# Gated delta-rule and softmax-attention layer with gated branches and norms

A Trainium2 kernel in Tile, and a series of changes to it. Each change is traced through the code, then its result is given.

The kernel projects 256 tokens through `w_in`, runs a gated delta-rule branch and a softmax-attention branch, and merges them through `w_branch_a`, `w_branch_b` and `w_out`. TensorE multiplies F32R operands split into `hi` and `lo` parts into the PSUM pools `acc` and `aux`; ScalarE and VectorE split, gate and evacuate, and DMAs bring weights and shuffle blocks through DRAM tiles. Side work is written as generators in queues such as `gq`, `vq` and `aq`; each `tick()` inside a projection lowers a queue's wait by 0.5 and runs the front generator when the wait is used up, so the code order follows from tick counts. Most large SBUF tiles share single-slot tags of `big`. The scheduler derives the semaphore waits between conflicting tile accesses from those accesses, may reorder unpinned work, and keeps instructions passed to `pin` in program order.

## The inputs

The reference program's inputs, by name, type and shape:

~~~text
x: float32 [1, 256, 2048]
pre_norm_w: float32 [1, 2048]
w_in: float32 [1, 2048, 12304]
conv_w: float32 [1, 4, 3072]
a_log: float32 [1, 8]
dt_bias: float32 [1, 8]
gdn_norm_w: float32 [1, 128]
w_branch_a: float32 [1, 1024, 2048]
w_branch_b: float32 [1, 1024, 2048]
w_out: float32 [1, 2048, 2048]
post_norm_w: float32 [1, 2048]
~~~

## The kernel

This version passes the check below. Parts that the changes do not touch are left out, as marked.

~~~python
from contextlib import ExitStack
import concourse.bass as bass
import concourse.tile as tile
from concourse import mybir
from concourse.masks import make_identity
from concourse._compat import with_exitstack
F32 = mybir.dt.float32
F32R = mybir.dt.float32r
BF16 = mybir.dt.bfloat16
AF = mybir.ActivationFunctionType
ALU = mybir.AluOpType
AX = mybir.AxisListType
P = 128
EPS = 1e-6
NEG = -1e30
WARM = 2
WARM2 = 1
STATS = 1, 2, 4, 5
PG_WAIT = 3.5
PGT_WAIT = 1
D_WAIT = 6.5
SC_WAIT = 4
T_WAIT = (5, 4, 4, 4)
M_WAIT = 2
W_WAIT = 5
L_WAIT = 4.5
LC_WAIT = 5.5
INV = (0.6, 2)
SLOW = 8
V_WAIT1 = 3
V_WAIT2 = 5
SV_WAIT = 1
OS_WAIT = 3
A_WAIT1 = 1.5
A_WAIT2 = 1.5
A_WAIT3 = 5
A_WAIT4 = 1
G_WAIT = 1.5
ORDER = (
    "q0 mv0 zg0 q1 kq2 kq3 zg1 v0 v1 v2 ga0 zm0 zm1 mv1 v3 mk0 mk1 mk2 mk3 ga1 ga2 ua0 ua1"
).split()
class Halves:
    def __init__(self, *halves):
        self.halves = halves
    def __getitem__(self, i):
        p, k, *rest = i
        n = self.halves[0].shape[1]
        first = k.start if isinstance(k, slice) else k
        o = first // n * n
        k = slice(k.start - o, k.stop - o) if isinstance(k, slice) else k - o
        return self.halves[first // n][(p, k, *rest)]
class Queue:
    def __init__(self):
        self.items = []
        self.wait = 0.0
    def add(self, gen):
        self.items.append(gen)
    def tick(self):
        self.wait -= 0.5
        while self.items and self.wait <= 1e-6:
            try:
                self.wait += next(self.items[0])
            except StopIteration:
                self.items.pop(0)
        if not self.items:
            self.wait = 0.0
    def drain(self):
        while self.items:
            self.tick()
@with_exitstack
# ... lines 71 to 85 left out
):
    nc = tc.nc
    B, S, D = x.shape
    NT = S // P
    KT = D // P
    H = a_log.shape[1]
    HD = gdn_norm_w.shape[1]
    GW = H * HD
    NTAP = conv_w.shape[1]
    assert B == 1 and NT == 2 and HD == P and H == 8
    xf = x.rearrange("b s d -> (b s) d")
    of = out.rearrange("b s d -> (b s) d")
# ... lines 98 to 101 left out
    CQ, CK, CV, CZ = 0, GW, 2 * GW, 3 * GW
    CMQ = 4 * GW + 2 * H
    CMK, CMV, CMZ = CMQ + GW, CMQ + 2 * GW, CMQ + 3 * GW
    CGA = CMQ + 4 * GW
    CGB = CGA + D
    cst = ctx.enter_context(tc.tile_pool(name="cst", bufs=1))
    big = ctx.enter_context(tc.tile_pool(name="big", bufs=1))
    wraw = ctx.enter_context(tc.tile_pool(name="wraw", bufs=3))
    wspl = ctx.enter_context(tc.tile_pool(name="wspl", bufs=3))
    wk = ctx.enter_context(tc.tile_pool(name="wk", bufs=2))
    dram = ctx.enter_context(tc.tile_pool(name="dram", bufs=1, space=bass.MemoryType.DRAM))
    early = ExitStack()
    wf = early.enter_context(tc.tile_pool(name="wf", bufs=8))
    acc = ctx.enter_context(tc.tile_pool(name="acc", bufs=4, space=bass.MemoryType.PSUM))
    aux = ctx.enter_context(tc.tile_pool(name="aux", bufs=4, space=bass.MemoryType.PSUM))
    def acc_tile(name):
        return acc.tile([P, 512], F32, tag="acc", name=name)
    def aux_tile(name):
        return aux.tile([P, 512], F32, tag="aux", name=name)
    gq, vq, mq = Queue(), Queue(), Queue()
    aq, bq = Queue(), Queue()
    after = [0]
    extra = []
    held = []
    def tick():
        after[0] -= 0.5
        for q in (gq, vq, mq, *(() if held else (aq, bq)), *extra):
            q.tick()
    pin = tc.keep_in_program_order
    def mm(*args, **kwargs):
        return pin(nc.tensor.matmul(*args, **kwargs))
    def tr(*args):
        return pin(nc.tensor.transpose(*args))
    NCV = 3 * GW // P
    nba = 2 * H
    ZG = (0, 348, 696, GW + nba)
    ZW, ZBA = ZG[3] - ZG[2], GW - ZG[2]
    nrow = cst.tile([KT, P], F32, name="nrow")
    rawk = [big.tile([P, KT // 2, 512], F32, tag=f"g{i}", name=f"rawf_k{i}") for i in range(2)]
    ones = cst.tile([P, P], F32, name="ones")
    nc.vector.memset(ones, 1.0)
    warm = aux_tile("warm")
    for i in range(WARM):
        mm(warm[:, :P], ones, ones, start=True, stop=True)
    pfirst = [acc_tile(f"a_k0_{m}") for m in range(4)]
    zeros = rawk[1][:, KT // 2 - 1]
    nc.vector.memset(zeros, 0.0)
    mm(pfirst[0], ones, zeros, start=True, stop=False)
    nc.scalar.dma_start(rawk[0][:, 0, :P], w_in[:P, CK : CK + P])
    nc.scalar.dma_start(nrow, pre_norm_w.rearrange("o (k p) -> (o k) p", p=P))
    prow = big.tile([P, P], F32, tag="ga", name="prow")
    xall = big.tile([P, NT, D], F32, tag="u1", name="x")
    xs = [xall[:, t, :] for t in range(NT)]
    for c in range(KT // 2):
        for t in range(NT):
            cs = slice(c * 256, (c + 1) * 256)
            nc.sync.dma_start(xs[t][:, cs], xf[t * P : (t + 1) * P, cs])
        for k in range(2 * c, 2 * c + 2):
            c0 = 0 if k else P
            nc.sync.dma_start(rawk[k // 8][:, k % 8, c0:], w_in[k * P : (k + 1) * P, CK + c0 : CK + 512])
    ident = cst.tile([P, P], F32, name="ident")
    make_identity(nc, ident)
    rstd = cst.tile([P, NT], F32, name="rstd")
    epst = cst.tile([P, 1], F32, name="epst")
# ... lines 166 to 170 left out
    adrow = cst.tile([1, nba], F32, name="adrow")
    nc.sync.dma_start(adrow[:, :H], a_log)
    nc.sync.dma_start(adrow[:, H:], dt_bias)
    mask_t = cst.tile([P, P], F32, name="mask_t")
# ... lines 175 to 178 left out
    tri_u = cst.tile([P, P], F32, name="tri_u")
# ... lines 180 to 183 left out
    mask_m = cst.tile([P, 2 * P], F32, name="mask_m")
# ... lines 185 to 194 left out
    xps = [cst.tile([P, NTAP - 1 + S], F32, name=f"xp_{i}") for i in range(3)]
# ... lines 196 to 199 left out
    def split(raw, shape, name):
        splits[0] += 1
        pool = fourth[0] if fourth and splits[0] % 4 == 0 else wspl
        hi = pool.tile(shape, F32R, tag="hi", name=f"hi_{name}")
        lo = pool.tile(shape, F32R, tag="lo", name=f"lo_{name}")
        nc.scalar.copy(hi, raw)
        nc.vector.tensor_tensor(lo, raw, hi.bitcast(F32), op=ALU.subtract)
        return hi, lo
    ncol = cst.tile([P, KT], F32, name="ncol")
    hT = Halves(*(big.tile([P, KT // 2, 2 * S], F32R, tag=f"hT{i}", name=f"hT_{i}") for i in range(2)))
    ssx = cst.tile([P, NT, 4], F32, name="ssx")
    def turn(c):
        pts = [aux_tile(f"hTp_{c}_{i}") for i in range(1 if c else 2)]
        pts = [pts[0][:, :S], pts[-1][:, S:]]
        for k in range(2):
            for t in range(NT):
                f = (2 * c + k) * P
                tr(pts[k][:, t * P : (t + 1) * P], xs[t][:, f : f + P], ident)
        return pts
    def turned(c, pt):
        hi = wspl.tile([P, 2, 512], F32R, tag="hi", name=f"hi_k0_{c}")
        lo = wspl.tile([P, 2, 512], F32R, tag="lo", name=f"lo_k0_{c}")
        for i in range(2):
            k = 2 * c + i
            pr, raw = pt[i], rawk[k // 8][:, k % 8]
            begin = 0 if k else P
            if k == 0:
                pin(nc.scalar.copy(hi[:, i, :P], raw[:, :P]))
                pin(nc.vector.tensor_tensor(lo[:, i, :P], raw[:, :P], hi[:, i, :P].bitcast(F32), op=ALU.subtract))
            pin(nc.scalar.activation(hT[:, k, :S], pr, AF.Copy, scale=ncol[:, k : k + 1]))
            pin(nc.scalar.copy(hi[:, i, begin:], raw[:, begin:]))
            pin(
                nc.vector.scalar_tensor_tensor(
                    hT[:, k, S:], pr, ncol[:, k : k + 1], hT[:, k, :S].bitcast(F32), op0=ALU.mult, op1=ALU.subtract
                )
            )
            pin(
                nc.vector.tensor_tensor(
                    lo[:, i, begin:], raw[:, begin:], hi[:, i, begin:].bitcast(F32), op=ALU.subtract
                )
            )
            parts.append((hi[:, i], lo[:, i]))
    def stats(c):
        cs = slice(c * 512, (c + 1) * 512)
        for t in range(NT):
            j0 = wk.tile([P, 512], BF16, tag="jy", name=f"jx_{c}_{t}")
# ... lines 246 to 253 left out
    nrstd = cst.tile([P, NT], F32, name="nrstd")
    qscale = cst.tile([P, NT], F32, name="qscale")
    dgs = [wf.tile([P, P], F32, tag="f256", name=f"dg_{t}") for t in range(NT)]
    def root():
        pin(nc.scalar.activation(rstd, rstd, AF.Sqrt, bias=epst, scale=1.0 / D))
    def factors():
        pin(nc.vector.reciprocal(rstd, rstd))
        pin(nc.vector.tensor_scalar_mul(nrstd, rstd, -1.0))
        pin(nc.vector.tensor_scalar_mul(qscale, rstd, float(HD) ** -0.5))
        for t in range(NT):
            pin(nc.vector.tensor_scalar_mul(dgs[t], ident, rstd[:, t : t + 1]))
# ... lines 265 to 300 left out
    rrow = cst.tile([P, S], F32, name="rrow")
# ... lines 302 to 305 left out
    pcol = cst.tile([P, P], F32, name="pcol")
# ... lines 307 to 310 left out
    nad = cst.tile([P, nba], F32, name="nad")
    nc.vector.tensor_copy(nad, pcp[:, P : P + nba])
    na, dtb = nad[:, :H], nad[:, H:]
    def proj_t(col, name):
        pts = [acc_tile(f"a_{name}_{m}") for m in range(2)]
        for kb in range(2):
            raw = wraw.tile([P, 8, 256], F32, tag="raw", name=f"raw_{name}_{kb}")
            nc.sync.dma_start(
                raw, w_in[kb * 1024 : (kb + 1) * 1024, col : col + 256].rearrange("(k p) c -> p k c", p=P)
            )
            for m in range(2):
                hi, lo = split(raw[:, :, m * P : (m + 1) * P], [P, 8, P], f"{name}_{kb}_{m}")
                for k0 in range(0, 8, 2):
                    ks = range(k0, k0 + 2)
                    for kk in ks:
                        k = kb * 8 + kk
                        mm(pts[m], hi[:, kk, :], hT[:, k, :], start=(k == 0), stop=False)
                    for kk in ks:
                        k = kb * 8 + kk
                        mm(pts[m][:, :S], lo[:, kk, :], hT[:, k, :S], start=False, stop=(k == KT - 1))
                    if k0 % 4 == 2:
                        tick()
        return pts
    def proj_n(w, col, stat, nk, name, width=512, bank=acc_tile):
        pts = [bank(f"a_{name}_{t}")[:, :width] for t in range(NT)]
        for kb in range(nk // 4):
            raw = wraw.tile([P, 4, width], F32, tag="raw", name=f"raw_{name}_{kb}")
            nc.sync.dma_start(raw, w[kb * 512 : (kb + 1) * 512, col : col + width].rearrange("(k p) c -> p k c", p=P))
            for u in range(2):
                hi, lo = split(raw[:, 2 * u : 2 * u + 2, :], [P, 2, width], f"{name}_{kb}_{u}")
                for kk in range(2):
                    k = kb * 4 + u * 2 + kk
                    for t in range(NT):
                        sh = stat[:, k, t * P : (t + 1) * P]
                        sl = stat[:, k, S + t * P : S + (t + 1) * P]
                        mm(pts[t], sh, hi[:, kk, :], start=(k == 0), stop=False)
                        mm(pts[t], sh, lo[:, kk, :], start=False, stop=False)
                        mm(pts[t], sl, hi[:, kk, :], start=False, stop=(k == nk - 1))
                    tick()
        return pts
    beta = cst.tile([P, NT, H], F32, name="beta")
    gcol = cst.tile([P, NT, H], F32, name="gcol")
    gx = cst.tile([P, H], F32, name="gx")
    dec = big.tile([P, H, 3 * P], F32, tag="u1", name="dec")
# ... lines 355 to 357 left out
    def decays():
        pbt = [pt[:, ZBA:ZW] for pt in pzg]
        zz = cst.tile([P, NT, H], F32, name="zz")
        sp = cst.tile([P, NT, H], F32, name="sp")
# ... lines 362 to 391 left out
        grs = cst.tile([nba, P], F32, name="grs")
        nc.vector.tensor_copy(grs, pgt[0:nba, :P])
        g_d = dram.tile([nba, P], F32, name="g_d")
        nc.gpsimd.dma_start(g_d, grs)
        grow = big.tile([P, NT, H, P], F32, tag="z0", name="grow")
# ... lines 397 to 421 left out
        one = wk.tile([P, 2], F32, tag="mx", name="one")
        pin(nc.vector.memset(one, 1.0))
        identity.append(big.tile([P, 16, 64], F32, tag="tv", name="tv"))
# ... lines 425 to 440 left out
    def halves(pt, name):
        y = wf.tile([P, S], F32, tag="f256", name=f"y_{name}")
        nc.scalar.copy(y, pt[:, S:])
        nc.vector.tensor_tensor(y, pt[:, :S], y, op=ALU.add)
        return y
    def conv_silu(y, m, late=None):
        xp = xps[xpi[0] % 3]
        xpi[0] += 1
# ... lines 449 to 458 left out
    HG = H // 2
    gsl, gvt = [], []
    for g in range(2):
        gt = big.tile([P, HG * 6 * P + NT * HG * P], F32, tag=f"g{g}", name=f"gdn_{g}")
        gsl.append(gt[:, : HG * 6 * P].rearrange("p (h n) -> p h n", h=HG))
        gvt.append(gt[:, HG * 6 * P :].rearrange("p (t h e) -> p t h e", t=NT, h=HG))
    def sl(h):
        return gsl[h // HG][:, h % HG, :]
    def vt(t, h):
        return gvt[h // HG][:, t, h % HG, :]
    nrm = cst.tile([P, 2, NT, H], F32, name="nrm")
    ssk, ssq = nrm[:, 0], nrm[:, 1]
    cj = cst.tile([P, NT, H], F32, name="cj")
    sk = cst.tile([P, NT, H], F32, name="sk")
    ssoo = cst.tile([P, NT, H], F32, name="ssoo")
    fo = cst.tile([P, NT, H], F32, name="fo")
    l_d = dram.tile([4, H, 64, 64], F32, name="l_d")
    t_d = dram.tile([4, H, 64, 64], F32, name="t_d")
    sc_left = [H]
    def score_pair(h, kT, qT):
        kqs = []
        for m in range(2):
            kq = big.tile([P, 2, 2 * S], F32R, tag=("tt", "tw")[m], name=f"kq_{h + m}")
# ... lines 482 to 491 left out
        for m in range(2):
            for t in range(NT):
                i = 2 * m + t
                jq = wk.tile([P, P], BF16, tag="jq", name=f"jq_{h + m}_{t}")
# ... lines 496 to 506 left out
    def scores(h, kq):
# ... lines 508 to 513 left out
        jk = wk.tile([P, P], BF16, tag="jk", name=f"jk_{h}")
# ... lines 515 to 544 left out
    def lazily(make):
        made = []
        def get():
            if not made:
                made.append(make())
            return made[0]
        return get
    def zm_tile():
        assert not decaying
        return big.tile([P, H // 2, NT, 2 * P], F32, tag="z0", name="zm")
    z_tiles = {
        "zg": lazily(lambda: big.tile([P, NT, GW], F32, tag="z2", name="zg")),
# ... lines 557 to 559 left out
    def gate_columns(n, t, c0, c1):
        if n == "zm":
            return zm()[:, c0 // S : c1 // S, t, :]
        return zg()[:, t, c0:c1]
    def silu_out(n, c0, c1, pts):
        for t in range(NT):
            pin(
                nc.scalar.activation(
                    gate_columns(n, t, c0, c1), pts[t][:, : c1 - c0], AF.Silu, scale=rstd[:, t : t + 1]
                )
            )
    def silu_gate(n, c):
        c0, c1 = (ZG[c], ZG[c + 1]) if n == "zg" else (c * 512, (c + 1) * 512)
        silu_out(n, c0, c1, proj_n(w_in, {"zg": CZ, "zm": CMZ}[n] + c0, hT, KT, f"{n}{c}", c1 - c0))
    kTs = [[] for _ in range(H // 2)]
    def keys(p):
        pk = proj_t(CK + 2 * p * P, f"k{2 * p}")
        kTs[p] += [halves(pk[m], f"k{2 * p + m}") for m in range(2)]
        for m in range(2):
            conv_silu(kTs[p][m], H + 2 * p + m)
    def queries(p):
# ... lines 581 to 583 left out
        for m in range(2):
            conv_silu(qTs[m], h + m)
        gq.add(score_pair(h, kTs[p], qTs))
        if p == H // 2 - 1:
            gq.add(inverse())
            gq.add(solve())
    inv = []
    def inverse():
        lc = big.tile([P, 64, 64], F32, tag="u1", name="lc")
        (tv,) = identity
        tw = big.tile([P, 16, 64], F32, tag="tw", name="tw")
        rows = [slice(16 * r, 16 * r + 16) for r in range(4)]
        yield 0.5
        for js in rows:
            nc.gpsimd.dma_start(lc[0:32, js], l_d.rearrange("b h j i -> (b h) j i")[:, js])
        def copy(r, g):
            pin(nc.scalar.copy(lc[32 * g : 32 * g + 32, rows[r]], lc[0:32, rows[r]]))
        yield LC_WAIT
        for g in range(1, 4):
            copy(0, g)
        for j in range(63):
            if j < 48 and j % 16 in (4, 7, 10):
                copy(j // 16 + 1, (j % 16 - 1) // 3)
            n, r = j // 4 + 1, 63 - j
            pin(
                nc.vector.tensor_tensor(
                    tw[:, :n, :r],
                    lc[:, j : j + 1, j + 1 :].to_broadcast([P, n, r]),
                    tv[:, :n, j : j + 1].to_broadcast([P, n, r]),
                    op=ALU.mult,
                )
            )
            pin(nc.vector.tensor_tensor(tv[:, :n, j + 1 :], tv[:, :n, j + 1 :], tw[:, :n, :r], op=ALU.subtract))
            yield INV[after[0] > 0]
        for g in range(4):
            nc.gpsimd.dma_start(
                t_d.rearrange("b h (c g) i -> g (b h) c i", g=4)[g], tv[32 * g : 32 * g + 32]
            )
        while vq.items or v_left[0]:
            yield 0.5
        for t, tag in enumerate(("tt", "tw")):
            tl = big.tile([P, H, P], F32, tag=tag, name=f"inv_{t}")
            inv.append(tl)
            nc.gpsimd.memset(tl[64:P, :, 0:64], 0.0)
            for p_ in range(2):
                ps = slice(p_ * 64, p_ * 64 + 64)
                nc.gpsimd.dma_start(tl[ps, :, ps], t_d[2 * t + p_].rearrange("h c i -> c h i"))
        yield L_WAIT
        lo_, hi_ = slice(0, 64), slice(64, 128)
        tmp = big.tile([P, NT, H, 64], F32, tag="tv", name="tmp")
        def blocks(name):
            pts = [aux_tile(f"{name}_{t}") for t in range(NT)]
            return [pt.rearrange("p (h c) -> p h c", h=H) for pt in pts]
        pb = blocks("tl")
        for t in range(NT):
            for h in range(H):
                tr(pb[t][lo_, h, :], inv[t][lo_, h, 0:64], ident[lo_, lo_])
            nc.scalar.copy(tmp[lo_, t], pb[t][lo_])
        yield SV_WAIT
        pb = blocks("ltl")
        for t in range(NT):
            for h in range(H):
                mm(pb[t][hi_, h, :], sl(h)[lo_, t * 4 * P + 64 : t * 4 * P + 128], tmp[lo_, t, h], start=True, stop=True)
            nc.scalar.copy(tmp[hi_, t], pb[t][hi_])
        yield SV_WAIT
        pb = blocks("tlt")
        for t in range(NT):
            for h in range(H):
                mm(pb[t][lo_, h, :], tmp[hi_, t, h], inv[t][hi_, h, 64:128], start=True, stop=True)
            nc.vector.tensor_scalar_mul(inv[t][lo_, :, 64:128], pb[t][lo_], -1.0)
        yield SV_WAIT
    def moved(blocks, back, name):
        n = blocks.shape[1] // 4
        d = dram.tile([4, P, n], F32, name=f"{name}_d")
        nc.gpsimd.dma_start(d.rearrange("i (r j) x -> (i r) (j x)", j=4), blocks)
        nc.gpsimd.dma_start(back.rearrange("p (i x) -> p i x", i=4), d.rearrange("i k x -> k i x"))
    def v_tok(h, vTs):
        yield V_WAIT1
        tl = big.tile([P, 2, 4 * P], F32, tag="tt", name=f"vx_{h}")
        blocks = tl[:, 0].rearrange("p (j m t c) -> p m t j c", j=4, m=2, t=NT)
        for m in range(2):
            nc.vector.transpose(blocks[:, m], vTs[m].rearrange("p (t r j) -> p t j r", t=NT, j=4))
        moved(tl[:, 0], tl[:, 1], f"vx_{h}")
        yield V_WAIT2
        while sc_left[0]:
            yield 1
        back = tl[:, 1].rearrange("p (i m t c) -> p t m i c", i=4, m=2, t=NT)
        for t in range(NT):
            nc.vector.tensor_tensor(
                gvt[h // HG][:, t, h % HG : h % HG + 2, :].rearrange("p m (i c) -> p m i c", i=4),
                back[:, t],
                sk[:, t, h : h + 2].unsqueeze(2).unsqueeze(3).to_broadcast([P, 2, 4, 32]),
                op=ALU.mult,
            )
    v_left = [H // 2]
    def values(p):
        h = 2 * p
        pv_ = proj_t(CV + h * P, f"v{h}")
        vTs = [halves(pv_[m], f"v{h + m}") for m in range(2)]
        for m in range(2):
            conv_silu(vTs[m], 2 * H + h + m)
        vq.add(v_tok(h, vTs))
        v_left[0] -= 1
        after[0] = SLOW
    ga_ = big.tile([P, D // 512, NT, 512], F32, tag="ga", name="ga")
    spare = ga_[:, D // 512 - 1].rearrange("p t n -> p (t n)")
    def ga(c, t):
        return ga_[:, c, t, :]
    def free_tile(shape, dtype, tag, name):
        gq.drain()
        return big.tile(shape, dtype, tag=tag, name=name)
    gb_tile = lazily(lambda: free_tile([P, D // 512, NT, 512], F32, "g1", "gb"))
    obs = []
    def ob_tile():
        while not obs:
            gq.tick()
        return obs[0]
    def gate_place(n, c, t):
        return ga(c, t) if n == "ga" else gb_tile()[:, c, t, :]
    def sigmoid_gate(n, col, c):
        pts = proj_n(w_in, col + c * 512, hT, KT, f"{n}{c}")
        for t in range(NT):
            nc.scalar.activation(gate_place(n, c, t), pts[t], AF.Sigmoid, scale=rstd[:, t : t + 1])
    oaT = [None]
    oas, tqs = [], []
    formed = []
    sq = Queue()
    extra.append(sq)
    def block(w, c, h, x):
        return w[h * 512 : (h + 1) * 512, (c + x) * 512 : (c + x + 1) * 512].rearrange("(k p) c -> p k c", p=P)
    def fetch(tq, w, c, order):
        for i in order:
            nc.gpsimd.dma_start(tq[i], block(w, c, *((0, 0), (1, 1), (0, 1))[i]))
    def weight_sums(tq, w, c, wait):
        yield wait
        for o, a in ((0, 2), (1, 0)):
            for u in range(2):
                us = slice(2 * u, 2 * u + 2)
                pin(nc.vector.tensor_tensor(tq[o][:, us], tq[o][:, us], tq[a][:, us], op=ALU.add))
                yield 1
            if o == 0:
                nc.gpsimd.dma_start(tq[2], block(w, c, 1, 1), accum_op=ALU.add)
        formed.append(True)
    def prepare(tq, w, c, order):
        fetch(tq, w, c, order)
        formed.clear()
        sq.add(weight_sums(tq, w, c, T_WAIT[len(tqs)]))
        tqs.append(tq)
    def product(a, raw, banks, first, name):
        for u in range(2):
            hi, lo = split(raw[:, 2 * u : 2 * u + 2, :], [P, 2, 512], f"{name}_{u}")
            for kk in range(2):
                k = 2 * u + kk
                for (ah, al), pt, new in zip(a, banks, first):
                    mm(pt, ah[:, k], hi[:, kk, :], start=(new and k == 0), stop=False, skip_group_check=True)
                    mm(pt, ah[:, k], lo[:, kk, :], start=False, stop=False, skip_group_check=True)
                    mm(pt, al[:, k], hi[:, kk, :], start=False, stop=(k == 3), skip_group_check=True)
                tick()
    def quarters(x):
        def quarter(t, h):
            ks = slice(4 * h, 4 * h + 4)
            return x[:, ks, t * P : (t + 1) * P], x[:, ks, S + t * P : S + (t + 1) * P]
        return quarter
    def load(w, h, c, name):
        raw = wraw.tile([P, 4, 512], F32, tag="raw", name=f"raw_{name}{c}_{h}")
        nc.sync.dma_start(raw, w[h * 512 : (h + 1) * 512, c * 512 : (c + 1) * 512].rearrange("(k p) c -> p k c", p=P))
        return raw
    def seven(quarter, s_, tq, w, c, banks, name, fill=lambda i: None, done=lambda b: None):
        c11, c12, c21, c22 = banks
        s5 = tq[0][:, 0]
# ... lines 754 to 777 left out
    def steps(*fs):
        for f in fs:
            yield 0.5
            f()
    def later(f):
        yield 1
        f()
    def branch_pair(i):
        c = 2 * i
        while not oas:
            sq.tick()
            gq.tick()
        if i:
            bq.drain()
        if not fourth:
            aq.drain()
            early.close()
            fourth.append(ctx.enter_context(tc.tile_pool(name="wx", bufs=1)))
        c11, c12, c21, c22 = (acc_tile(f"a_ua{c}_{n}") for n in ("11", "12", "21", "22"))
        place = {id(c11): (c, 0), id(c12): (c + 1, 0), id(c21): (c, 1), id(c22): (c + 1, 1)}
        def done(b):
            cc, t = place[id(b)]
            nc.vector.tensor_tensor(ga(cc, t), ga(cc, t), b, op=ALU.mult)
        gate = gate_beside(*(("ga", 3, CGA), ("gb", 0, CGB))[i])
        def beside(j):
            if j == 3:
                if i == 0:
                    z = [z_tile(k, "ua2") for k in range(3)]
                    prepare(z, wa, 2, (0, 1, 2))
                else:
                    gb23 = gb_tile()[:, 2:4].rearrange("p c t n -> p (c t) n")
                    prepare((gb23, z_tile(0, "ub"), z_tile(2, "ub")), wb, 0, (0, 2, 1))
            gate(j)
        seven(quarters(oaT[0]), oas, tqs[-1], wa, c, (c11, c12, c21, c22), f"ua{c}", fill=beside, done=done)
        if i == 1:
            iq.add(input_sums())
# ... lines 814 to 816 left out
        def gate(h):
            raw = load(w_in[:, col : col + D], h, g, n)
            product([quarter(0, h), quarter(1, h)], raw, pts, [h == 0] * 2, f"{n}{g}_{h}")
            if h == 3:
                for t in range(NT):
                    nc.scalar.activation(gate_place(n, g, t), pts[t], AF.Sigmoid, scale=rstd[:, t : t + 1])
        return gate
    def z_tile(i, name):
        return big.tile([P, 4, 512], F32, tag=f"z{i}", name=f"tq_{name}_{i}")
# ... lines 826 to 828 left out
    def sum_tiles(name):
        tls = [big.tile([P, 2, 4, P], F32R, tag=tg, name=f"{name}_{tg}") for tg in ("tt", "tw", "tv")]
        last = [wk.tile([P, 4, P], F32R, tag="s", name=f"{name}4_{p}") for p in ("hi", "lo")]
        return [tl[:, 0] for tl in tls] + last[:1], [tl[:, 1] for tl in tls] + last[1:]
    def input_sums():
        hi, lo = sum_tiles("obs")
        l = big.tile([P, 4, 4, P], F32, tag="z1", name="obs_f")
        l = [l[:, i] for i in range(4)]
        quarter = quarters(obs[0])
        def whole(o, t, h):
            a, b = (x.bitcast(F32) for x in quarter(t, h))
            nc.vector.tensor_tensor(l[o], a, b, op=ALU.add)
        def less(o, a, b):
            nc.vector.tensor_tensor(l[o], l[a], l[b], op=ALU.subtract)
        def part(i):
            nc.scalar.copy(hi[i], l[i])
            nc.vector.tensor_tensor(lo[i], l[i], hi[i].bitcast(F32), op=ALU.subtract)
# ... lines 846 to 865 left out
    def solve():
        oT = big.tile([P, H, 2 * S], F32R, tag="u1", name="oaT")
# ... lines 868 to 881 left out
        def normed(t, oz):
            pso = [aux_tile(f"so_{t}_{g}") for g in range(2)]
            for g, ps in enumerate(pso):
                for hh in range(4):
                    h = g * 4 + hh
                    o_ = slice(hh * P, (hh + 1) * P)
                    if t == 0:
                        mm(ps[:, o_], sl(h)[:, 2 * P : 3 * P], vt(0, h), start=True, stop=True)
                    else:
                        mm(ps[:, o_], sl(h)[:, 3 * P : 4 * P], vt(0, h), start=True, stop=False)
                        mm(ps[:, o_], sl(h)[:, 5 * P : 6 * P], vt(1, h), start=False, stop=True)
            for g, ps in enumerate(pso):
                for hh in range(4):
                    h = g * 4 + hh
                    jq = wk.tile([P, P], BF16, tag="jq", name=f"jo_{t}_{h}")
                    nc.scalar.activation(
                        jq, ps[:, hh * P : (hh + 1) * P], AF.Square, accum_out=ssoo[:, t, h : h + 1]
                    )
                yield 0.5
            nc.vector.tensor_scalar(
                fo[:, t, :], ssq[:, t, :], EPS, EPS * P, op0=ALU.add, op1=ALU.mult
            )
            nc.vector.scalar_tensor_tensor(
                fo[:, t, :], ssoo[:, t, :], 1.0 / P, fo[:, t, :], op0=ALU.mult, op1=ALU.add
            )
            nc.scalar.activation(fo[:, t, :], fo[:, t, :], AF.Sqrt)
            nc.vector.reciprocal(fo[:, t, :], fo[:, t, :])
            for g in range(2):
                for hh in range(4):
                    h = g * 4 + hh
                    nc.vector.scalar_tensor_tensor(
                        oz[:, g, hh, :],
                        pso[g][:, hh * P : (hh + 1) * P],
                        fo[:, t, h : h + 1],
                        zg()[:, t, h * P : (h + 1) * P],
                        op0=ALU.mult,
                        op1=ALU.mult,
                    )
                yield 0.5
        gn = pcol[:, NTAP * NCV : NTAP * NCV + 1]
        def halved(hi, lo, p3):
            nc.scalar.activation(hi, p3, AF.Copy, scale=gn)
            nc.vector.scalar_tensor_tensor(lo, p3, gn, hi.bitcast(F32), op0=ALU.mult, op1=ALU.subtract)
        def turned_outputs(ozs):
            a = {}
            for t in (1, 0):
                for g in range(2):
                    pt = aux_tile(f"ot_{t}_{g}")
                    for hh in range(4):
                        tr(pt[:, hh * P : (hh + 1) * P], ozs[t][:, g, hh, :], ident)
                    a[t, g] = pt.rearrange("p (h n) -> p h n", n=P)
            for t in (1, 0):
                for g in range(2):
                    ks = slice(4 * g, 4 * g + 4)
                    halved(oT[:, ks, t * P : (t + 1) * P], oT[:, ks, S + t * P : S + (t + 1) * P], a[t, g])
                yield 1
            oa_f = big.tile([P, 2, 4, P], F32, tag="tv", name="oa_f")
            x, y = (oa_f[:, i] for i in range(2))
            nc.scalar.copy(x, a[1, 1])
            nc.vector.tensor_tensor(a[1, 1], a[1, 0], x, op=ALU.subtract)
            nc.scalar.copy(y, a[0, 0])
            nc.vector.tensor_tensor(a[0, 0], a[1, 1], y, op=ALU.subtract)
            nc.scalar.copy(x, a[0, 0])
            yield 1
            nc.vector.tensor_tensor(a[0, 1], a[0, 1], x, op=ALU.add)
            nc.vector.tensor_tensor(a[1, 0], y, a[1, 0], op=ALU.subtract)
            yield 1
            sums = [None] * 4
            for i, o, tag in ((0, (1, 1), "tt"), (1, (0, 0), "tw"), (3, (0, 1), None), (2, (1, 0), "tv")):
                if tag:
                    tl = big.tile([P, 2, 4, P], F32R, tag=tag, name=f"oas_{i}")
                    sums[i] = tl[:, 0], tl[:, 1]
                else:
                    sums[i] = [wk.tile([P, 4, P], F32R, tag="s", name=f"oas_{i}_{n}") for n in ("hi", "lo")]
                halved(*sums[i], a[o])
                yield 1
            oas.extend(sums)
        while vq.items or v_left[0]:
            yield 1
        for t, which in ((0, 0), (0, 1), (1, 0)):
            step(t, which)
            yield SV_WAIT
        ozs = [big.tile([P, 2, HG, P], F32, tag=tg, name=f"oz_{t}") for t, tg in enumerate(("tv", "tw"))]
        for t in range(NT):
            yield from normed(t, ozs[t])
        obs.append(big.tile([P, H, 2 * S], F32R, tag="g0", name="obT"))
        tg = big.tile([P, 2, 4, 512], F32, tag="g1", name="tq_g")
        tz = big.tile([P, 4, 512], F32, tag="z2", name="tq_z")
        tq = tg[:, 0], tg[:, 1], tz
        prepare(tq, wa, 0, (0, 2, 1))
        yield OS_WAIT
        while attended[0] < H:
            yield 0.5
        held.append(True)
        yield from turned_outputs(ozs)
        held.pop()
    mv = big.tile([P, NT, GW], F32, tag="z1", name="mv")
    def attention_values(c):
        pts = proj_n(w_in, CMV + c * 512, hT, KT, f"mv{c}")
        for t in range(NT):
            nc.scalar.activation(mv[:, t, c * 512 : (c + 1) * 512], pts[t], AF.Copy, scale=rstd[:, t : t + 1])
    attended = [0]
    def attend(h, qTs, kTs):
        yield A_WAIT1
        ss, mxs, sms = [], [], []
        for m in range(2):
            qT, kT = qTs[m], kTs[m]
            ps = aux_tile(f"ms_{h + m}")
            mm(ps[:, 0:P], qT[:, :P], kT[:, :P], start=True, stop=True)
            mm(ps[:, P : 3 * P], qT[:, P:], kT, start=True, stop=True)
            s = wk.tile([P, 3 * P], F32, tag="s", name=f"s_{h + m}")
            mx = wk.tile([P, 2], F32, tag="mx", name=f"mx_{h + m}")
            sm = wk.tile([P, 2], F32, tag="sm", name=f"sm_{h + m}")
            nc.vector.scalar_tensor_tensor(
                s[:, 0:P], ps[:, 0:P], qscale[:, 0:1], mask_m[:, P:], op0=ALU.mult, op1=ALU.add
            )
            nc.vector.scalar_tensor_tensor(
                s[:, P:], ps[:, P : 3 * P], qscale[:, 1:2], mask_m, op0=ALU.mult, op1=ALU.add
            )
            nc.vector.tensor_reduce(mx[:, 0:1], s[:, 0:P], axis=AX.X, op=ALU.max, negate=True)
            nc.vector.tensor_reduce(mx[:, 1:2], s[:, P:], axis=AX.X, op=ALU.max, negate=True)
            nc.scalar.activation(s[:, 0:P], s[:, 0:P], AF.Exp, bias=mx[:, 0:1], accum_out=sm[:, 0:1])
            nc.scalar.activation(s[:, P:], s[:, P:], AF.Exp, bias=mx[:, 1:2], accum_out=sm[:, 1:2])
            nc.vector.reciprocal(sm, sm)
            ss.append(s)
            sms.append(sm)
        yield A_WAIT2
        for s, sm in zip(ss, sms):
            nc.scalar.activation(s[:, 0:P], s[:, 0:P], AF.Copy, scale=sm[:, 0:1])
            nc.scalar.activation(s[:, P:], s[:, P:], AF.Copy, scale=sm[:, 1:2])
        yield 0.5
        blocks = spare[:, : 6 * P]
        to = blocks.rearrange("p (i m b r) -> p m b i r", i=4, m=2, b=3)
        for m in range(2):
            nc.vector.transpose(to[:, m], ss[m].rearrange("p (b c i) -> p b i c", b=3, i=4))
        back = wk.tile([P, 6 * P], F32, tag="pT", bufs=1, name=f"pT_{h}")
        moved(blocks, back, f"pT_{h}")
        pT = back.rearrange("p (j m b r) -> p m b j r", j=4, m=2, b=3)
        attended[0] += 2
        yield A_WAIT3
        gate = zm()[:, h // 2].rearrange("p t x -> p (t x)").rearrange("p (j m t r) -> p m t j r", j=4, m=2, t=NT)
        for m in range(2):
            po = aux_tile(f"po_{h + m}")
            hc = slice((h + m) * P, (h + m + 1) * P)
            mm(po[:, :S], mv[:, 0, hc], pT[:, m, 0:2], start=True, stop=False)
            mm(po[:, P:S], mv[:, 1, hc], pT[:, m, 2], start=False, stop=True)
            nc.vector.tensor_tensor(
                gate[:, m], po[:, :S].rearrange("p (t j r) -> p t j r", t=NT, j=4), gate[:, m], op=ALU.mult
            )
        bq.add(split_attention(h, gate))
    def split_attention(h, om):
        yield A_WAIT4
        while not obs:
            yield 0.5
        obT = obs[0]
        for m in range(2):
            hi, lo = (obT[:, h + m, c0 : c0 + S].rearrange("p (t j r) -> p t j r", t=NT, j=4) for c0 in (0, S))
            nc.scalar.copy(hi, om[:, m])
            nc.vector.tensor_tensor(lo, om[:, m], hi.bitcast(F32), op=ALU.subtract)
        yield 0.5
    def turned_gate():
        blocks = spare[:, : 4 * P]
        to = blocks.rearrange("p (i m t r) -> p t m i r", i=4, m=2, t=NT)
        for p in range(H // 2):
            yield G_WAIT
            x = zm()[:, p]
            for t in range(NT):
                nc.vector.transpose(to[:, t], x[:, t].rearrange("p (m c i) -> p m i c", m=2, i=4))
            moved(blocks, x.rearrange("p t x -> p (t x)"), f"zm_{p}")
    def attention(p):
        h = 2 * p
        pq = proj_t(CMQ + h * P, f"mq{h}")
        qTs = [halves(pq[m], f"mq{h + m}") for m in range(2)]
        pk = proj_t(CMK + h * P, f"mk{h}")
        kTs = [halves(pk[m], f"mk{h + m}") for m in range(2)]
        for m in range(2):
            nc.vector.tensor_tensor(kTs[m], kTs[m], rrow, op=ALU.mult)
        aq.add(attend(h, qTs, kTs))
    merged = []
    wq = Queue()
    extra.append(wq)
    def weighted(c, pb, wait=1):
        yield wait
# ... lines 1065 to 1071 left out
    def branch(c):
        wq.add(weighted(c, proj_n(wb, c * 512, ob_tile(), H, f"ub{c}"), W_WAIT))
    for m in range(4):
        kTs[m // 2].append(halves(pfirst[m], f"k{m}"))
    pzg = proj_n(w_in, CZ + ZG[2], hT, KT, "zg2", ZW, aux_tile)
    late.append(lambda: silu_out("zg", ZG[2], GW, pzg))
    gq.add(decays())
    for m in range(4):
        conv_silu(kTs[m // 2][m % 2], H + m, late)
    for blk in ORDER:
        n, c = blk[:2].rstrip("0123456789"), int(blk[-1])
        if n in ("q", "kq"):
            if n == "kq":
                keys(c)
            queries(c)
        elif n in ("zg", "zm"):
            silu_gate(n, c)
        elif n == "v":
            values(c)
        elif n == "mv":
            attention_values(c)
        elif n == "mk":
            if not c:
                bq.add(turned_gate())
            attention(c)
        elif n == "ua":
            branch_pair(c)
        else:
            sigmoid_gate(n, {"ga": CGA, "gb": CGB}[n], c)
    gq.drain()
    def ready(cond):
        while not cond():
            for q in (dq, sq, iq, wq, mq):
                q.tick()
    sigmoid_gate("gb", CGB, 1)
# ... lines 1107 to 1119 left out
    mT = [big.tile([P, KT // 2, 2 * S], F32R, tag="u1", name="mT_0")]
    SH, SL = sum_tiles("sum")
    def freed(i):
        return gb_tile()[:, i // 2, i % 2, :]
    sf = [freed(i).rearrange("p (k n) -> p k n", n=P) for i in range(4)]
    y_sums, turned_blocks = [], []
    def merge(c):
        while c not in merged:
            yield 0.5
        yield M_WAIT
# ... lines 1130 to 1162 left out
    root = wk.tile([P, 1], F32, tag="rstd", name="root")
# ... lines 1164 to 1166 left out
    mT.append(big.tile([P, KT // 2, 2 * S], F32R, tag="hT0", name="mT_1"))
# ... lines 1168 to 1171 left out
    def beside_first(i):
        if i < 2:
            product([ob(0, i), ob(1, i)], load(wb, i, 3, "ub"), pb, [i == 0] * 2, f"ub3_{i}")
        if i == 1:
            wq.add(weighted(3, pb))
            mq.add(merge(3))
            spare = big.tile([P, 2, 4, 512], F32, tag="hT1", name="tq_y2")
# ... lines 1179 to 1183 left out
    postw = big.tile([P, D], F32, tag="z2", name="postw")
    nc.gpsimd.dma_start(postw, post_norm_w.broadcast_to([P, D]))
    yw = [big.tile([P, D], F32, tag=f"z{1 - t}", name=f"yw_{t}") for t in range(NT)]
    ssy_ = cst.tile([P, NT, 4], F32, name="ssy")
    ssy = [ssy_[:, t] for t in range(NT)]
    def weigh(c, t, pt, i=None, c0=0, width=512):
        jy = wk.tile([P, 512], BF16, tag="jy", name=f"jy_{c}_{t}_{c0}")[:, :width]
        cs = slice(c * 512 + c0, c * 512 + c0 + width)
        i = c if i is None else i
        pin(nc.scalar.activation(jy, pt, AF.Square, accum_out=ssy[t][:, i : i + 1]))
        pin(nc.vector.tensor_tensor(yw[t][:, cs], pt, postw[:, cs], op=ALU.mult))
    def so_far(t, first=None):
        rb = wk.tile([P, 2], F32, tag="mx", name=f"rb_{t}_{first is None}")[:, 0:1]
# ... lines 1197 to 1202 left out
    def finish(t, rb):
        rs = wk.tile([P, 1], F32, tag="rstd", name=f"rs_{t}")
# ... lines 1205 to 1218 left out
    def rest(c, h, pts):
        product([second_half(t, h) for t in range(NT)], load(wo, 2 + h, c, "y"), pts, [False, False], f"y{c}_{h}")
    parts = []
    def last_parts(kb):
        raw = load(wo, kb, 3, "y")
        tl = big.tile([P, 2, 2, 2, 512], F32R, tag=("g0", "hT1")[kb - 2], name=f"keep_{kb}")
# ... lines 1225 to 1246 left out
    hx = big.tile([P, NT, D], F32, tag="u1", name="hx")
# ... lines 1248 to 1257 left out
    def last(t, pt, c0, width):
        for k in range(8):
            hi, lo = (x[:, k % 2, c0 : c0 + width] for x in parts[k // 2])
            sh, sl_ = (x[:, k % 4] for x in second_half(t, k // 4))
            mm(pt, sh, hi, start=False, stop=False, skip_group_check=True)
            mm(pt, sh, lo, start=False, stop=False, skip_group_check=True)
            mm(pt, sl_, hi, start=False, stop=(k == 7), skip_group_check=True)
# ... lines 1265 to 1275 left out
_INS = ["x", "pre_norm_w", "w_in", "conv_w", "a_log", "dt_bias", "gdn_norm_w", "w_branch_a", "w_branch_b", "w_out", "post_norm_w"]
_OUTS = [((1, 256, 2048), "float32")]
def kernel(**inputs):
# ... lines 1279 to 1285 left out
    for name in _INS:
        a = _np.ascontiguousarray(inputs[name])
        arrays[f"in_{name}_dram"] = a
        args.append(nc.dram_tensor(f"in_{name}_dram", a.shape, _mybir.dt.from_np(a.dtype), kind="ExternalInput").ap())
    for i, (shape, dtype) in enumerate(_OUTS):
        dt = _mybir.dt.from_np(_np.dtype(dtype))
        args.append(nc.dram_tensor(f"out_{i}_dram", shape, dt, kind="ExternalOutput").ap())
# ... lines 1293 to 1298 left out
~~~

## The check

Each version is built for the chip and then run in the instruction-level simulator with its race detector on. The run must end, and the outputs must be finite and agree with the reference within bounds. A version can fail by a data race (a PSUM bank conflict among them), a semaphore race, a deadlock, NaN or inf, wrong values, a read of memory that it has not written, or a refusal by the build. The simulator fills memory that was never written with NaN and refuses most reads of bytes that still belong to an earlier tile. Tile gives a tile its slot at its first write; tiles of one tag take their slots in the order in which the code first writes them, while other ready work may be reordered; a deadlock over slots is found when the kernel is built.

## Change 1, to the kernel above

~~~diff
--- before.py
+++ after.py
@@ -652,11 +652,11 @@
                 mm(pb[t][lo_, h, :], tmp[hi_, t, h], inv[t][hi_, h, 64:128], start=True, stop=True)
             nc.vector.tensor_scalar_mul(inv[t][lo_, :, 64:128], pb[t][lo_], -1.0)
         yield SV_WAIT
-    def moved(blocks, back, name):
+    def moved(blocks, back, name, writer=nc.gpsimd):
         n = blocks.shape[1] // 4
         d = dram.tile([4, P, n], F32, name=f"{name}_d")
-        nc.gpsimd.dma_start(d.rearrange("i (r j) x -> (i r) (j x)", j=4), blocks)
-        nc.gpsimd.dma_start(back.rearrange("p (i x) -> p i x", i=4), d.rearrange("i k x -> k i x"))
+        pin(writer.dma_start(d.rearrange("i (r j) x -> (i r) (j x)", j=4), blocks))
+        pin(nc.gpsimd.dma_start(back.rearrange("p (i x) -> p i x", i=4), d.rearrange("i k x -> k i x")))
     def v_tok(h, vTs):
         yield V_WAIT1
         tl = big.tile([P, 2, 4 * P], F32, tag="tt", name=f"vx_{h}")
~~~

The change gives `moved` a `writer` argument, defaulting to `nc.gpsimd` and set by no caller, and pins both of its DMAs in program order. Two things are to be checked: whether the pinned DMAs, the unpinned instructions that feed them and the tiles of `tt` and `pT` admit an order without deadlock, and whether each read of `d` into `back` waits until the write from `blocks` has landed.

Each call of `moved` issues its two DMAs with no `yield` between them, directly after the `nc.vector.transpose` calls that fill `blocks`. `vq` runs one generator at a time, so the multiplies that read `vx_0` are issued before the transposes that first write `vx_2`. The `kq_` tiles that `score_pair` puts in `tt` are fed by `kT` and `qT`, not by `moved`. `aq` is serial too, and `pT` has `bufs=1`: the matmuls that read `pT_0` are issued before the load that first writes `pT_2`. No `yield` changes, so each tag's tiles are first written in the same order. No wait of a pinned DMA leads to a later pinned DMA, and no circle closes.

The write fills all of `d`, and the load reads all of it. The Trainium skill ("DMA: Bandwidth & Descriptors") states that sharing a queue does not order a read behind a write; only the full completion count of 16 does. The pin is thus not what protects the load. Both DMAs name the tile `d`, and that dependency makes the load wait for the write's completion.

Verdict: it passes the check.

Result: the version passed the check.

## Change 2, to the kernel above

~~~diff
--- before.py
+++ after.py
@@ -23,12 +23,12 @@
 T_WAIT = (5, 4, 4, 4)
 M_WAIT = 2
 W_WAIT = 5
-L_WAIT = 4.5
+L_WAIT = 6
 LC_WAIT = 5.5
-INV = (0.6, 2)
+INV = (0.56, 2)
 SLOW = 8
 V_WAIT1 = 3
-V_WAIT2 = 5
+V_WAIT2 = 6
 SV_WAIT = 1
 OS_WAIT = 3
 A_WAIT1 = 1.5
@@ -627,7 +627,7 @@
             nc.gpsimd.memset(tl[64:P, :, 0:64], 0.0)
             for p_ in range(2):
                 ps = slice(p_ * 64, p_ * 64 + 64)
-                nc.gpsimd.dma_start(tl[ps, :, ps], t_d[2 * t + p_].rearrange("h c i -> c h i"))
+                pin(nc.gpsimd.dma_start(tl[ps, :, ps], t_d[2 * t + p_].rearrange("h c i -> c h i")))
         yield L_WAIT
         lo_, hi_ = slice(0, 64), slice(64, 128)
         tmp = big.tile([P, NT, H, 64], F32, tag="tv", name="tmp")
@@ -655,8 +655,8 @@
     def moved(blocks, back, name):
         n = blocks.shape[1] // 4
         d = dram.tile([4, P, n], F32, name=f"{name}_d")
-        nc.gpsimd.dma_start(d.rearrange("i (r j) x -> (i r) (j x)", j=4), blocks)
-        nc.gpsimd.dma_start(back.rearrange("p (i x) -> p i x", i=4), d.rearrange("i k x -> k i x"))
+        pin(nc.gpsimd.dma_start(d.rearrange("i (r j) x -> (i r) (j x)", j=4), blocks))
+        pin(nc.gpsimd.dma_start(back.rearrange("p (i x) -> p i x", i=4), d.rearrange("i k x -> k i x")))
     def v_tok(h, vTs):
         yield V_WAIT1
         tl = big.tile([P, 2, 4 * P], F32, tag="tt", name=f"vx_{h}")
@@ -669,11 +669,13 @@
             yield 1
         back = tl[:, 1].rearrange("p (i m t c) -> p t m i c", i=4, m=2, t=NT)
         for t in range(NT):
-            nc.vector.tensor_tensor(
-                gvt[h // HG][:, t, h % HG : h % HG + 2, :].rearrange("p m (i c) -> p m i c", i=4),
-                back[:, t],
-                sk[:, t, h : h + 2].unsqueeze(2).unsqueeze(3).to_broadcast([P, 2, 4, 32]),
-                op=ALU.mult,
+            pin(
+                nc.vector.tensor_tensor(
+                    gvt[h // HG][:, t, h % HG : h % HG + 2, :].rearrange("p m (i c) -> p m i c", i=4),
+                    back[:, t],
+                    sk[:, t, h : h + 2].unsqueeze(2).unsqueeze(3).to_broadcast([P, 2, 4, 32]),
+                    op=ALU.mult,
+                )
             )
     v_left = [H // 2]
     def values(p):
~~~

The change retunes `L_WAIT`, `INV` and `V_WAIT2` and pins the loads from `t_d`, both DMAs of `moved` and the multiplies in `v_tok`. The change retunes nothing else here: two things are to be checked: whether the pinned loads into `inv` follow all four unpinned writes of `t_d`, and whether the pinned multiplies and DMAs of `v_tok` can run in program order beside `inverse` while both use tag `tt`.

Write `g` stores `tv[32 * g : 32 * g + 32]` into the rows of `t_d` that are `g` modulo 4, 16 of the 64 rows of every block. A load reads a whole block `t_d[2 * t + p_]`, so each of the four loads overlaps all four writes. The writes stand earlier in `inverse`, and each load carries four read-after-write dependencies on `t_d`. The writes need only `tv`, finished by the pinned subtract at `j = 62`, so a pinned load never holds up a write that it needs.

`v_tok` uses `tt` alone. `inverse` keeps its scratch in `tw` and asks for `tt` only with `inv_0`, after `while vq.items or v_left[0]`. By then all four `v_tok` generators have issued their multiplies. `inv_1` follows the scratch `tw`, last read at `j = 62`. `V_WAIT1` and what `gq` issues before `inverse` are unchanged, so `vx_0` keeps its place in `tt`.

A pinned multiply can delay a later pinned step of the `j` loop, but its chain of load, write and transposes needs no such step, so program order can be followed.

Verdict: it passes the check.

Result: the version passed the check.

## Change 3, on top of change 2

~~~diff
--- before.py
+++ after.py
@@ -35,7 +35,7 @@
 A_WAIT2 = 1.5
 A_WAIT3 = 5
 A_WAIT4 = 1
-G_WAIT = 1.5
+G_WAIT = (4, 5)
 ORDER = (
     "q0 mv0 zg0 q1 kq2 kq3 zg1 v0 v1 v2 ga0 zm0 zm1 mv1 v3 mk0 mk1 mk2 mk3 ga1 ga2 ua0 ua1"
 ).split()
@@ -652,10 +652,10 @@
                 mm(pb[t][lo_, h, :], tmp[hi_, t, h], inv[t][hi_, h, 64:128], start=True, stop=True)
             nc.vector.tensor_scalar_mul(inv[t][lo_, :, 64:128], pb[t][lo_], -1.0)
         yield SV_WAIT
-    def moved(blocks, back, name):
+    def moved(blocks, back, name, writer=nc.gpsimd):
         n = blocks.shape[1] // 4
         d = dram.tile([4, P, n], F32, name=f"{name}_d")
-        pin(nc.gpsimd.dma_start(d.rearrange("i (r j) x -> (i r) (j x)", j=4), blocks))
+        pin(writer.dma_start(d.rearrange("i (r j) x -> (i r) (j x)", j=4), blocks))
         pin(nc.gpsimd.dma_start(back.rearrange("p (i x) -> p i x", i=4), d.rearrange("i k x -> k i x")))
     def v_tok(h, vTs):
         yield V_WAIT1
@@ -1015,9 +1015,9 @@
         blocks = spare[:, : 6 * P]
         to = blocks.rearrange("p (i m b r) -> p m b i r", i=4, m=2, b=3)
         for m in range(2):
-            nc.vector.transpose(to[:, m], ss[m].rearrange("p (b c i) -> p b i c", b=3, i=4))
+            pin(nc.vector.transpose(to[:, m], ss[m].rearrange("p (b c i) -> p b i c", b=3, i=4)))
         back = wk.tile([P, 6 * P], F32, tag="pT", bufs=1, name=f"pT_{h}")
-        moved(blocks, back, f"pT_{h}")
+        moved(blocks, back, f"pT_{h}", nc.scalar)
         pT = back.rearrange("p (j m b r) -> p m b j r", j=4, m=2, b=3)
         attended[0] += 2
         yield A_WAIT3
@@ -1041,15 +1041,16 @@
             nc.scalar.copy(hi, om[:, m])
             nc.vector.tensor_tensor(lo, om[:, m], hi.bitcast(F32), op=ALU.subtract)
         yield 0.5
-    def turned_gate():
-        blocks = spare[:, : 4 * P]
+    zq = Queue()
+    extra.append(zq)
+    def turned_gate(p):
+        yield G_WAIT[p > 0]
+        blocks = ga_[:, 2, p % 2]
         to = blocks.rearrange("p (i m t r) -> p t m i r", i=4, m=2, t=NT)
-        for p in range(H // 2):
-            yield G_WAIT
-            x = zm()[:, p]
-            for t in range(NT):
-                nc.vector.transpose(to[:, t], x[:, t].rearrange("p (m c i) -> p m i c", m=2, i=4))
-            moved(blocks, x.rearrange("p t x -> p (t x)"), f"zm_{p}")
+        x = zm()[:, p]
+        for t in range(NT):
+            pin(nc.vector.transpose(to[:, t], x[:, t].rearrange("p (m c i) -> p m i c", m=2, i=4)))
+        moved(blocks, x.rearrange("p t x -> p (t x)"), f"zm_{p}")
     def attention(p):
         h = 2 * p
         pq = proj_t(CMQ + h * P, f"mq{h}")
@@ -1093,8 +1094,7 @@
         elif n == "mv":
             attention_values(c)
         elif n == "mk":
-            if not c:
-                bq.add(turned_gate())
+            zq.add(turned_gate(c))
             attention(c)
         elif n == "ua":
             branch_pair(c)
~~~

The change runs `turned_gate` once per pair from its own queue `zq`, stages it in `ga_[:, 2]`, and writes the `pT` blocks to DRAM from `nc.scalar` with more pins. Two things are to be checked: whether each `turned_gate(p)` is issued before `attend` multiplies that pair's `zm`, and whether every staging read of `ga_[:, 2]` is issued before `sigmoid_gate` writes its gates there.

One `proj_t` calls `tick()` 8 times, so `attention(c)` spans 16 ticks, and `zq.add(turned_gate(c))` comes just before it. The first tick starts the generator and leaves a wait of 3.5 for `p = 0` and 4.5 otherwise. The body therefore runs at tick 8 or tick 10 and ends there, leaving `zq` empty for the next pair. `aq.add(attend(h, qTs, kTs))` comes after tick 16. Both transposes and both DMAs on `zm()[:, p]` are thus issued before that pair's `attend` exists, and its multiply waits for the load as a reader of `zm`.

All four staging uses of `ga_[:, 2]` are issued by tick 10 of `mk3`. In `ORDER`, `ga1` and `ga2` follow, with 16 ticks each, before `sigmoid_gate` writes `ga(2, t)`. The activation therefore waits for the staging DMA as an earlier reader of those bytes. Pairs 0 and 2, and 1 and 3, share a half in the same tracked way.

`attend` still stages in `spare`, `ga_[:, 3]`. Its write of `d` now comes from `nc.scalar`, and the load on `nc.gpsimd` waits for it through `d`.

Verdict: it passes the check.

Result: the version passed the check.

## Change 4, on top of change 2

~~~diff
--- before.py
+++ after.py
@@ -616,8 +616,10 @@
             pin(nc.vector.tensor_tensor(tv[:, :n, j + 1 :], tv[:, :n, j + 1 :], tw[:, :n, :r], op=ALU.subtract))
             yield INV[after[0] > 0]
         for g in range(4):
-            nc.gpsimd.dma_start(
-                t_d.rearrange("b h (c g) i -> g (b h) c i", g=4)[g], tv[32 * g : 32 * g + 32]
+            pin(
+                nc.gpsimd.dma_start(
+                    t_d.rearrange("b h (c g) i -> g (b h) c i", g=4)[g], tv[32 * g : 32 * g + 32]
+                )
             )
         while vq.items or v_left[0]:
             yield 0.5
~~~

The change pins the four `nc.gpsimd` DMAs in `inverse` that write `tv` to `t_d`. Two things are to be checked: whether these writes, held in program order with the pinned DMAs of `moved`, leave an order in which `v_tok` and `inverse` both obtain tag `tt`, and whether the loads from `t_d` into `inv` wait until all four writes have landed.

The four writes read `tv`, last changed by the pinned subtract at `j = 62`. The loop behind it works on `lc`, `tw` and `tv`; it touches neither `tt` nor a DMA of `moved`. A DMA of `v_tok` that stands after these writes therefore waits for work that needs nothing that `vq` issues later. A DMA of `v_tok` that stands before them waits for its transposes into `vx_h`, and `vq` issues the multiplies of one `vx_` tile before the next is written. `inverse` asks for `tt` only with `inv_0`, first written by `nc.gpsimd.memset` after `while vq.items or v_left[0]`. At that point the eight pinned multiplies of the four `v_tok` generators are already issued, so the slot comes free without any later pinned instruction.

Each write covers 16 of the 64 rows in every block of `t_d`, and each load reads one whole block, so it overlaps all four. The Trainium skill ("DMA: Bandwidth & Descriptors") does not let issue order on a queue stand for landing. The loads follow in the code as readers of `t_d`, and that dependency makes each wait for four completions.

Verdict: it passes the check.

Result: the version passed the check.

## Change 5, on top of change 3

~~~diff
--- before.py
+++ after.py
@@ -35,7 +35,7 @@
 A_WAIT2 = 1.5
 A_WAIT3 = 5
 A_WAIT4 = 1
-G_WAIT = (4, 5)
+G_WAIT = (4, 5, 5, 7)
 ORDER = (
     "q0 mv0 zg0 q1 kq2 kq3 zg1 v0 v1 v2 ga0 zm0 zm1 mv1 v3 mk0 mk1 mk2 mk3 ga1 ga2 ua0 ua1"
 ).split()
@@ -122,10 +122,9 @@
     aq, bq = Queue(), Queue()
     after = [0]
     extra = []
-    held = []
     def tick():
         after[0] -= 0.5
-        for q in (gq, vq, mq, *(() if held else (aq, bq)), *extra):
+        for q in (gq, vq, mq, aq, bq, *extra):
             q.tick()
     pin = tc.keep_in_program_order
     def mm(*args, **kwargs):
@@ -616,8 +615,10 @@
             pin(nc.vector.tensor_tensor(tv[:, :n, j + 1 :], tv[:, :n, j + 1 :], tw[:, :n, :r], op=ALU.subtract))
             yield INV[after[0] > 0]
         for g in range(4):
-            nc.gpsimd.dma_start(
-                t_d.rearrange("b h (c g) i -> g (b h) c i", g=4)[g], tv[32 * g : 32 * g + 32]
+            pin(
+                nc.gpsimd.dma_start(
+                    t_d.rearrange("b h (c g) i -> g (b h) c i", g=4)[g], tv[32 * g : 32 * g + 32]
+                )
             )
         while vq.items or v_left[0]:
             yield 0.5
@@ -922,34 +923,38 @@
                 yield 0.5
         gn = pcol[:, NTAP * NCV : NTAP * NCV + 1]
         def halved(hi, lo, p3):
-            nc.scalar.activation(hi, p3, AF.Copy, scale=gn)
-            nc.vector.scalar_tensor_tensor(lo, p3, gn, hi.bitcast(F32), op0=ALU.mult, op1=ALU.subtract)
-        def turned_outputs(ozs):
+            hi, lo = (x.rearrange("p h (i y) -> p h i y", i=4) for x in (hi, lo))
+            nc.scalar.copy(hi, p3)
+            nc.vector.tensor_tensor(lo, p3, hi.bitcast(F32), op=ALU.subtract)
+        backs = [ga_[:, 1 + t].rearrange("p t n -> p (t n)") for t in range(NT)]
+        def turned(t, oz):
+            blocks = big.tile([P, H * P], F32, tag=("tt", "tv")[t], name=f"ot_{t}")
+            to = blocks.rearrange("p (j h y) -> p j h y", j=4, h=H)
+            for g in range(2):
+                hs = slice(g * HG, (g + 1) * HG)
+                pin(nc.vector.transpose(to[:, :, hs], oz[:, g].rearrange("p h (r j) -> p j h r", j=4)))
+            moved(blocks, backs[t], f"ot_{t}", nc.scalar)
+        def turned_outputs():
             a = {}
-            for t in (1, 0):
+            for t in range(NT):
+                whole_t = backs[t].rearrange("p (i h y) -> p h i y", i=4, h=H)
                 for g in range(2):
-                    pt = aux_tile(f"ot_{t}_{g}")
-                    for hh in range(4):
-                        tr(pt[:, hh * P : (hh + 1) * P], ozs[t][:, g, hh, :], ident)
-                    a[t, g] = pt.rearrange("p (h n) -> p h n", n=P)
-            for t in (1, 0):
+                    a[t, g] = whole_t[:, g * HG : (g + 1) * HG]
+            for t in range(NT):
                 for g in range(2):
                     ks = slice(4 * g, 4 * g + 4)
                     halved(oT[:, ks, t * P : (t + 1) * P], oT[:, ks, S + t * P : S + (t + 1) * P], a[t, g])
-                yield 1
-            oa_f = big.tile([P, 2, 4, P], F32, tag="tv", name="oa_f")
-            x, y = (oa_f[:, i] for i in range(2))
-            nc.scalar.copy(x, a[1, 1])
-            nc.vector.tensor_tensor(a[1, 1], a[1, 0], x, op=ALU.subtract)
-            nc.scalar.copy(y, a[0, 0])
-            nc.vector.tensor_tensor(a[0, 0], a[1, 1], y, op=ALU.subtract)
-            nc.scalar.copy(x, a[0, 0])
+                    yield 0.5
+            nc.vector.tensor_tensor(a[1, 1], a[1, 0], a[1, 1], op=ALU.subtract)
+            nc.vector.tensor_tensor(a[1, 0], a[0, 0], a[1, 0], op=ALU.subtract)
             yield 1
-            nc.vector.tensor_tensor(a[0, 1], a[0, 1], x, op=ALU.add)
-            nc.vector.tensor_tensor(a[1, 0], y, a[1, 0], op=ALU.subtract)
+            nc.vector.tensor_tensor(a[0, 0], a[1, 1], a[0, 0], op=ALU.subtract)
+            nc.vector.tensor_tensor(a[0, 1], a[0, 1], a[0, 0], op=ALU.add)
             yield 1
             sums = [None] * 4
-            for i, o, tag in ((0, (1, 1), "tt"), (1, (0, 0), "tw"), (3, (0, 1), None), (2, (1, 0), "tv")):
+            for i, o, tag in ((0, (1, 1), "tt"), (1, (0, 0), "tw"), (2, (1, 0), "tv"), (3, (0, 1), None)):
+                while not tag and attended[0] < H:
+                    yield 0.5
                 if tag:
                     tl = big.tile([P, 2, 4, P], F32R, tag=tag, name=f"oas_{i}")
                     sums[i] = tl[:, 0], tl[:, 1]
@@ -966,17 +971,14 @@
         ozs = [big.tile([P, 2, HG, P], F32, tag=tg, name=f"oz_{t}") for t, tg in enumerate(("tv", "tw"))]
         for t in range(NT):
             yield from normed(t, ozs[t])
+            turned(t, ozs[t])
         obs.append(big.tile([P, H, 2 * S], F32R, tag="g0", name="obT"))
         tg = big.tile([P, 2, 4, 512], F32, tag="g1", name="tq_g")
         tz = big.tile([P, 4, 512], F32, tag="z2", name="tq_z")
         tq = tg[:, 0], tg[:, 1], tz
         prepare(tq, wa, 0, (0, 2, 1))
         yield OS_WAIT
-        while attended[0] < H:
-            yield 0.5
-        held.append(True)
-        yield from turned_outputs(ozs)
-        held.pop()
+        yield from turned_outputs()
     mv = big.tile([P, NT, GW], F32, tag="z1", name="mv")
     def attention_values(c):
         pts = proj_n(w_in, CMV + c * 512, hT, KT, f"mv{c}")
@@ -1044,8 +1046,8 @@
     zq = Queue()
     extra.append(zq)
     def turned_gate(p):
-        yield G_WAIT[p > 0]
-        blocks = ga_[:, 2, p % 2]
+        yield G_WAIT[p]
+        blocks = ga_[:, 2, p % 2] if p < 3 else spare[:, : 4 * P]
         to = blocks.rearrange("p (i m t r) -> p t m i r", i=4, m=2, t=NT)
         x = zm()[:, p]
         for t in range(NT):
~~~

The change transposes `ozs` with `nc.vector.transpose` and `moved` into `backs` inside `ga_`, makes `halved` a plain split, drops `held`, and alters pins and `G_WAIT`. Two things are to be checked: whether every use of `backs` is issued clear of the writes by `turned_gate` and `sigmoid_gate` to the same `ga_` columns, and whether the values reaching `oT` and `oas` carry the factor `gn` exactly once.

`backs[0]` is `ga_[:, 1]` and `backs[1]` is `ga_[:, 2]`. Counting ticks from the start of `mk0`, `turned_gate` stages pairs 0, 1 and 2 in `ga_[:, 2]` at ticks 8, 26 and 42, and pair 3 in `spare`. `v_tok(6)` ends at tick 18 at the earliest, so `inverse` passes its wait on `vq` at tick 19 or later. `L_WAIT`, three `SV_WAIT` yields, three steps and two `normed` calls take 32 more ticks, so `turned(1, ...)` comes after all staging in `ga_[:, 2]`. `ga1` and `ga2` write their columns only after ticks 80 and 96. How far `turned_outputs` has got by then depends in part on lines left out, but the second point already decides the outcome.

In the version it starts from, `gn` enters in `halved`: as `scale=gn` for `hi` and as the scalar operand for `lo`. The new `halved` is `nc.scalar.copy(hi, p3)` and a plain subtract. `normed` forms `oz` from `pso`, `fo` and `zg()` alone, and `turned` only transposes and moves it. `turned_outputs` takes `a` straight from `backs`. None of these reads `gn` any more, though it is still defined.

The factor is thus applied zero times. `oT` and the four `oas` sums are all unscaled, so every product of the `w_branch_a` branch is formed from wrong operands and the output disagrees with the reference.

Verdict: it gives wrong values.

Result: the version gave wrong values.

~~~text
output 0 (1, 256, 2048): relative error 3.371e-02 (under 2e-2 is asked for); farthest at (0, 96, 1466): 0.619080126285553 for 0.9117451906204224
~~~
